# A change to a kernel

A Trainium2 kernel in raw Bass. Each change is traced through the code before it is run; then its result is given, and at the end why.

## The inputs

From the reference program:

~~~python
D_MODEL = 1024
BATCH = 1
SEQ = 256
DEPTH = 1
CHUNK = 64
N_MEM = 256
EPS = 1e-6
SB_HEADS = 8
SB_HEAD_DIM = 64
SB_WIDTH = SB_HEADS * SB_HEAD_DIM
SB_Q_BLOCK = 128
GDN_HEADS = 4
GDN_HEAD_DIM = 128
GDN_WIDTH = GDN_HEADS * GDN_HEAD_DIM
CONV_WIDTH = 4
X_HEADS = 4
X_HEAD_DIM = D_MODEL // X_HEADS
PEER_HEADS = 8
PEER_KEYS = 128
PEER_EXPERTS = PEER_KEYS * PEER_KEYS
PEER_TOPK = 16
PEER_QDIM = 256
PEER_TOKEN_BLOCK = 128
IN_SPLIT_SIZES = (SB_WIDTH, SB_WIDTH, SB_WIDTH, GDN_WIDTH, GDN_WIDTH, GDN_WIDTH, GDN_WIDTH,
                  GDN_HEADS, GDN_HEADS, D_MODEL, D_MODEL)
IN_COLS = 3 * SB_WIDTH + 4 * GDN_WIDTH + 2 * GDN_HEADS + 2 * D_MODEL
GLA_HEADS = 4
GLA_DK = 128
GLA_DV = 128
GLA_LOWRANK = 16
GLA_TAU = 16.0
GLA_QK = GLA_HEADS * GLA_DK
GLA_V = GLA_HEADS * GLA_DV
SGU_GROUPS = 4
SGU_GROUP_DIM = 128
SGU_BLOCK = 128
SGU_W = SGU_GROUPS * SGU_GROUP_DIM
PEER_DKEY = 256
PEER_NKEYS = 128
PEER_EXPERTS_2 = PEER_NKEYS * PEER_NKEYS
def setup_inputs(seed=0):
    out = dict(first_inputs(seed))
    for name, value in second_inputs(seed + 1).items():
        if name != "x":
            out[name + "_2"] = value
    return out
def setup_inputs(seed=0):
    import zlib
    import numpy as np
    out = dict(_drawn_inputs(seed))
    spreads = {}
    factors = {'g_cross': 3.327,
     'g_mem': 2.79,
     'gla_norm_g_2': 67.424,
     'sgu_ln_g_2': 154.462,
     'sgu_ln_b_2': 156.218,
     'sgu_b_2': 74.261,
     'g_peer': 3.065,
     'norm2_g_2': 21.175}
    for name, (base, spread) in spreads.items():
        noise = np.random.default_rng([zlib.crc32(name.encode()), seed]).standard_normal(out[name].shape)
        drawn = base * np.exp(spread * noise) if base else spread * noise
        out[name] = __import__('jax').numpy.asarray(drawn.astype(out[name].dtype))
    for name, factor in factors.items():
        out[name] = (out[name] * factor).astype(out[name].dtype)
    return out
~~~

## The kernel

This version passes the check below. Parts that the changes do not touch are left out, as marked.

~~~python
import itertools
from contextlib import ExitStack
import concourse.bass as bass
from concourse import mybir
ALU = mybir.AluOpType
ACT = mybir.ActivationFunctionType
AX = mybir.AxisListType
F32 = mybir.dt.float32
F32R = mybir.dt.float32r
I32 = mybir.dt.int32
U32 = mybir.dt.uint32
P = 128
S = 256
NT = S // P
# ... lines 15 to 22 left out
SB_HEADS, SB_DIM = 8, 64
SB_W = SB_HEADS * SB_DIM
GH, GD = 4, 128
GW = GH * GD
# ... lines 27 to 29 left out
PH, TOPK, NK = 8, 16, 128
LOWRANK = 16
GLA_TAU = 16.0
# ... lines 33 to 52 left out
        self.sem, self.base, self.n = sem, 0, 0
    def up(self, by=1):
        self.n += by
        return by
    def at(self, k):
        return self.base + k
class Core:
    def __init__(self, nc, ctx):
        self.nc, self.ctx, self.signals, self.names = nc, ctx, {}, {}
# ... lines 62 to 64 left out
        self.ps = ctx.enter_context(nc.psum_tensor("ps", [P, BANKS, BANK], F32))
# ... lines 66 to 69 left out
    def sb(self, name, shape, dt=F32, ctx=None, side=None):
        n = self.names[name] = self.names.get(name, 0) + 1
        name = name if n == 1 else f"{name}_{n}"
        return (ctx or self.ctx).enter_context(self.nc.sbuf_tensor(name, shape, dt, side=side))
    def open_layer(self, reuse=False):
# ... lines 75 to 78 left out
        self.XNT = tuple(self.sb(n, [P, KD, S], F32R, layer) for n in ("XNT_high", "XNT_low"))
# ... lines 80 to 168 left out
        self.K, self.src, self.units, self.dsts = K, src, units, dsts
# ... lines 170 to 175 left out
        K = self.K
        ps, mm = K.ps, K.nc.tensor.matmul
# ... lines 178 to 201 left out
        self.K, self.src, self.units, self.dst = K, src, units, dst
# ... lines 203 to 207 left out
        K = self.K
# ... lines 209 to 222 left out
    def add(self, v):
        u = self.added
        c = self.units[u][1]
        v.wait_ge(self.done.sem, self.base + u + 1)
        self.K.nc.vector.tensor_tensor(self.dst[:, 1, c:c + UNIT_COLS], self.K.ps[:, 6 + u % 2, 0:UNIT_COLS], self.dst[:, 1, c:c + UNIT_COLS],
                                       ALU.add).then_inc(self.out.sem, self.out.up())
        self.added += 1
class Setup:
    def __init__(self, K, A):
        self.K, self.A = K, A
# ... lines 233 to 241 left out
        self.K.nc.gpsimd.affine_select(out=ap, in_=ap, compare_op=op, fill=fillv, base=base, pattern=pattern,
                                       channel_multiplier=channel).then_inc(self.chk.sem, self.chk.up())
    def first(self):
        K, A, nc = self.K, self.A, self.K.nc
        with nc.Block() as block:
            @block.sync
            def _(sp):
                x_in = K.named("x_in")
                sp.dma_start(K.X[:, :, :], A["x"].rearrange("(t p) d -> p t d", p=P)).then_inc(x_in.sem, x_in.up(16))
            @block.gpsimd
            def _(pool):
                self.fill(K.ones[:, :], 1.0)
                self.fill(K.eps[:, :], EPS)
                self.fill(K.ident[:, :], 0.0)
                self.keep(K.ident[:, :], [[-1, P]], 0, 1, ALU.not_equal, 1.0)
# ... lines 257 to 261 left out
    def loads(self, sp):
        K, A = self.K, self.A
# ... lines 264 to 277 left out
    def transposes(self, pe):
        K, nc, ps = self.K, self.K.nc, self.K.ps
        pe.wait_ge(self.params_in.sem, 16 * 7)
        nc.tensor.transpose(ps[:, 6, 0:K.NPROW], K.prow[0:K.NPROW, :], K.ident[0:K.NPROW, 0:K.NPROW])
        for n in range(4):
            last = nc.tensor.transpose(ps[:, 7, n * P:(n + 1) * P], K.sgu_raw[:, n, :], K.ident[:, :])
        last.then_inc(self.params_ps.sem, self.params_ps.up())
    def copies(self, act):
        K, nc, ps = self.K, self.K.nc, self.K.ps
# ... lines 287 to 291 left out
        K, sig = self.K, self.K.named("gate_exp")
        act.wait_ge(self.params_in.sem, 16 * 7)
        K.nc.scalar.activation(K.a_exp[:, :], K.a_log[:, :], ACT.Exp).then_inc(sig.sem, sig.up())
    def constants(self, pool):
        K, chk, fill, keep, g = self.K, self.chk, self.fill, self.keep, self.K.nc.gpsimd
# ... lines 297 to 323 left out
        for b in range(2):
            r = slice(b * CH, (b + 1) * CH)
            for dst, src in ((K.id64, K.ident), (K.up64, K.upper), (K.low64, K.lower)):
# ... lines 327 to 333 left out
def cols_jobs(K, units, src, dst, op, engine, arg=None, scale=1.0):
    out, c = [], 0
    for n in units:
        cols = K.units[n][2]
        for off in range(0, cols, UNIT_COLS):
            k = min(2, (cols - off) // P)
            d, a = dst, arg
            if len(dst.shape) == 3:
                d = dst[:, c:c + k, :]
                a = arg[:, c:c + k, :] if arg is not None else None
            out.append(("T", n, src, off, P, k, d, op, engine, a, scale))
            c += k
    return out
NORM_JOBS = [("N", None, None, 0, 0, 0, None, None, "V", None, 1.0)] * 2 * NT
def rows_jobs(K, units, src, dst, op, engine, scale=1.0, tiles=NT):
    out, c = [], 0
    for n in units:
        cols = K.units[n][2]
        out.append(("R", n, src, 0, cols, tiles, dst[:, 0:tiles, c:c + cols], op, engine, None, scale))
        c += cols
    return out
def stage_project(K, jobs, splits=(), split_waits={}, conv=None, norm_next=False, sigmoid=None, queries=None,
                  norm=None, extra=None, setup=None, ahead=0):
    nc = K.nc
    ps = K.ps
    done, e_act, e_vec, step, wlo, s_hi, s_lo, padded, taps, silu, gate = (K.named(n) for n in (
        "projected", "evacuated_act", "evacuated_vec", "evacuation_step", "weights_low",
        "operand_high", "operand_low", "conv_padded", "conv_taps", "conv_silu", "gate_sigmoid"))
# ... lines 362 to 366 left out
        both = n_at is not None and n_at[0] == n_at[1]
# ... lines 368 to 388 left out
        K.used_at[jobs[j][1]] = done.n + j + 1 - ahead
    merged_at = min((j for j, _i in split_waits), default=0)
    prefetch = last_unit + 1 if queries else min(last_unit + 2, K.load_limit)
    with nc.Block() as block:
# ... lines 393 to 418 left out
        def _(pe):
            for j, (kind, n, src, off, m, k, dst, op, e, arg, scale) in enumerate(jobs):
# ... lines 421 to 426 left out
                if kind == "N":
# ... lines 428 to 430 left out
                    for i in range(4):
                        last = nc.tensor.transpose(ps[:, bank_of(j), i * P:(i + 1) * P],
                                                   n_rows[:, T, (half * 4 + i) * P:(half * 4 + i + 1) * P], K.ident[:, :])
# ... lines 434 to 461 left out
        def _(act):
# ... lines 463 to 472 left out
            if sigmoid is not None:
                nc.scalar.activation(sigmoid, sigmoid, ACT.Sigmoid).then_inc(gate.sem, gate.up())
            for j, (kind, n, src, off, m, k, dst, op, e, arg, scale) in enumerate(jobs):
                if norm and n_at and j == n_at[0]:
                    if norm_arrived:
                        act.wait_ge(norm_arrived.sem, 16)
                    for T in range(1 if both else NT):
                        nc.scalar.activation(K.XN[:, T, :], n_src[:, T, :], ACT.Square, scale=float(D) ** -0.5,
# ... lines 481 to 497 left out
                if e == "A":
                    act.wait_ge(done.sem, done.at(j + 1 - ahead))
                    nc.scalar.activation(dst, bank(j), op, scale=scale).then_inc(e_act.sem, e_act.up())
# ... lines 501 to 511 left out
        def _(v):
# ... lines 513 to 520 left out
            def convolve(c0):
                raw, cv = conv[0], conv[1]
# ... lines 523 to 525 left out
                for j in range(TAPS):
                    for c in range(c0, c0 + 2):
                        tap = K.pcol[:, j * 3 * GH + c:j * 3 * GH + c + 1]
                        if j == 0:
                            nc.vector.tensor_scalar(cv[:, c, :], raw[:, c, j:j + S], tap, None,
                                                    ALU.mult).then_inc(taps.sem, taps.up())
                        else:
                            v.wait_ge(taps.sem, taps.n - 1)
                            nc.vector.scalar_tensor_tensor(out=cv[:, c, :], in0=raw[:, c, j:j + S], scalar=tap,
                                                           in1=cv[:, c, :], op0=ALU.mult,
# ... lines 536 to 538 left out
            for j, (kind, n, src, off, m, k, dst, op, e, arg, scale) in enumerate(jobs):
# ... lines 540 to 566 left out
                if e == "V":
                    v.wait_ge(done.sem, done.at(j + 1 - ahead))
                    if op == "scale":
                        nc.vector.tensor_scalar(dst, bank(j), scale, None, ALU.mult).then_inc(e_vec.sem, e_vec.up())
# ... lines 571 to 574 left out
                    else:
                        if sigmoid is not None:
                            v.wait_ge(gate.sem, gate.at(1))
# ... lines 578 to 588 left out
def stage_stick_breaking(K, qT, kT, v_rows, o_pair, fill):
    nc = K.nc
    ps = K.ps
    G = 4
    NG = SB_HEADS // G
    A, R = G * S, G * (S + P)
# ... lines 595 to 597 left out
    with ExitStack() as ctx, nc.Block() as block:
# ... lines 599 to 668 left out
        def _(act):
# ... lines 670 to 675 left out
            for g in range(NG):
                act.wait_ge(abs_out.sem, abs_out.at(2 * (g + 1)))
                ac.activation(lg[:, g, :], lg[:, g, :], ACT.Exp, scale=-1.0).then_inc(a_step.sem, a_step.up())
# ... lines 679 to 690 left out
            for g in range(NG):
                act.wait_ge(o_ps.sem, o_ps.at(g + 1))
                ac.activation(o_pair[0][:, 2 * g:2 * g + 2, :], ps[:, 2 * g:2 * g + 2, 0:S], ACT.Copy).then_inc(o_out.sem, o_out.up())
        @block.vector
        def _(v):
# ... lines 696 to 698 left out
                    K.low(v, PARTS * (fill.units[1] + 1))
                v.wait_ge(a_step.sem, a_step.at(NG + g + 1))
                for z, l, t in ((wide(g), wide_of(lg, g), wide_of(sp_, g)), (tail(g), tail_of(lg, g), tail_of(sp_, g))):
                    ve.scalar_tensor_tensor(out=t, in0=z, scalar=0.0, in1=l, op0=ALU.max, op1=ALU.add).then_inc(sp_done.sem, sp_done.up())
            K.low(v, PARTS * (fill.units[2] + 1))
            K.low(v, PARTS * (fill.units[3] + 1))
            for g in range(NG):
                v.wait_ge(o_out.sem, o_out.at(g + 1))
                ve.tensor_tensor(o_pair[1][:, 2 * g:2 * g + 2, :], ps[:, 2 * g:2 * g + 2, 0:S],
                                 o_pair[0][:, 2 * g:2 * g + 2, :].bitcast(F32), ALU.subtract).then_inc(o_low.sem, o_low.up())
        @block.gpsimd
        def _(pool):
            def mask(t, g, sem, value, out):
                pool.wait_ge(sem, value)
                w = t[:, g, 0:A].rearrange("p (x s) -> p x s", s=S)[:, :, 0:P]
                for d in (w, t[:, g, A:R].rearrange("p (x s) -> p x s", s=P)):
                    last = nc.gpsimd.affine_select(out=d, in_=d, compare_op=ALU.is_gt, fill=0.0, base=0,
                                                   pattern=[[0, G], [1, P]], channel_multiplier=-1)
                last.then_inc(out.sem, out.up())
            for g in range(NG):
                mask(sp_, g, sp_done.sem, sp_done.at(2 * (g + 1)), sp_masked)
# ... lines 720 to 726 stand in the diff
    NB = NT * GH
    with ExitStack() as ctx, nc.Block() as block:
        def sb(name, shape, dt=F32):
            return K.sb("gd_" + name, shape, dt, ctx)
        def pairs(t):
            return t[:, :, :, :].rearrange("p t h c -> p (t h) c")
        def half(b):
            return slice(b * CH, (b + 1) * CH)
        sq = K.XN.rearrange("p t (h s) -> p (t h) s", s=S)
        osq = K.XN.rearrange("p t (h s) -> p t h s", h=GH)[:, :, :, 0:P]
        kr, vr = sb("kr", [P, NT, GH, P]), sb("vr", [P, NT, GH, P])
        last = fill.units[-1]
        small = sb("small", [P, 16, NT, GH])
        dtx, absx, expx, lnx, soft, g_, gcol, total, egc, ekd, beta_e, eb, beta = (small[:, i, :, :] for i in range(13))
        cd = sb("cd", [P, NT, 2, GH])
        gb = sb("gb", [P, NT, GH, P])
        e_lo, e_up, m_lo, m_up = (sb(n, [P, NT, GH, CH]) for n in ("e_lo", "e_up", "m_lo", "m_up"))
        X_, XT, ZT = (sb(n, [P, NT, GH, CH]) for n in ("X", "XT", "ZT"))
        Q_ = sb("Q", [P, len(LEVELS), NT, GH, CH])
        vb = sb("vb", [P, NT, GH, P])
        kbe, kd = (K.X[:, n, :].rearrange("p (t h c) -> p t h c", t=NT, h=GH) for n in range(2))
        u_ = gb
        wT = vr.rearrange("p t h c -> p (t h c)").rearrange("p (b t h c) -> p b t h c", b=2, t=NT, h=GH)
        states, scaled = kr, vb[:, 0, :, :]
        q_, k_, v_ = (cv[:, GH * n:GH * (n + 1), :] for n in range(3))
        egq, oT = k_, v_
        rows_ps, rows_out, squares, norm_ps, norm_inv, k_n, q_n = (sg(n) for n in (
            "rows_psum", "rows_out", "gd_squares", "gd_norm_psum", "inv_std", "normed", "gd_q_normalised"))
        dt_added, gate_exp, softplus, g_step, g_ready, beta_step, beta_rdy, gb_ready = (sg(n) for n in (
            "decay_logits", "gate_exp", "softplus", "gd_g_step", "gd_g", "gd_beta_step", "gd_beta", "gd_g_spread"))
        cum_ps, gc_ps, gc_all, cum_out, col_exp, diff_rdy, expo, dec, gc_exp = (sg(n) for n in (
            "gd_cum_psum", "gd_cum_chunk_psum", "gd_cum_all_psum", "gd_cum", "cum_exp", "gd_difference", "gd_exponents", "decays", "gd_cum_all_exp"))
        gram_k, gram_q, masks, low_beta, A_rdy, qk_rdy, kt_ps, kt_out = (sg(n) for n in (
            "gd_gram_k", "gd_gram_q", "gd_masked_gram", "gd_low_beta", "gd_A", "gd_qk", "keys_psum", "keys_out"))
        q_lev, x_first, z_ps, z_out, xT_ps, x_ps, xT_out, x_out = (sg(n) for n in (
            "gd_level_A", "gd_first_x_psum", "gd_z_psum", "gd_z", "gd_xT_psum", "gd_x_psum", "gd_xT", "gd_x"))
        rhs, be_rdy, sol_ps, w_ps, sol_out, w_out, qdec = (sg(n) for n in (
            "gd_rhs", "gd_beta_decayed", "gd_solved_psum", "gd_w_psum", "gd_solved", "gd_w", "gd_q_decayed"))
        ws_ps, v_new, kv_ps, scaled_rdy, state, o_ps, o_out = (sg(n) for n in (
# ... lines 766 to 772 stand in the diff
            return c.rearrange("p t h -> p (t h)")
        def bm(mask, n=NB):
            return mask.unsqueeze(1).to_broadcast([P, n, CH])
        def bank8(b):
            return ps[:, b, :].rearrange("p (g c) -> p g c", g=NB)
        def bank4(b):
            return ps[:, b, :].rearrange("p (h c) -> p h c", h=GH)
        def half4(b):
            return ps[:, b, 0:GH * CH].rearrange("p (h c) -> p h c", h=GH)
        @block.sync
        def _(sp):
            K.reload(sp, fill.units[5] + 1)
            sp.wait_ge(w_ps.sem, w_ps.at(1))
            sp.wait_ge(kv_ps.sem, kv_ps.at(NCH - 1))
            sp.dma_start(K.X[:, :, :], x_rows).then_inc(x_in.sem, x_in.up(16))
            K.reload(sp, last + 1)
            sp.wait_ge(x_in.sem, x_in.at(16))
        @block.gpsimd
        def _(pool):
            g = nc.gpsimd
            pool.wait_ge(g_ready.sem, g_ready.at(1))
            g.tensor_copy(gb.rearrange("p t h c -> p (t h) c"), bc(small2(g_), P)).then_inc(gb_ready.sem, gb_ready.up())
            pool.wait_ge(beta_rdy.sem, beta_rdy.at(1))
            g.tensor_tensor(pairs(m_lo), bm(K.low64[:, :]), bc(small2(beta), CH), ALU.mult).then_inc(low_beta.sem, low_beta.up())
            pool.wait_ge(A_rdy.sem, A_rdy.at(1))
            for n in range(1, len(LEVELS)):
                g.tensor_tensor(Q_[:, n, :, :, :].rearrange("p t h c -> p (t h) c"), pairs(e_lo), bm(K.level64[:, n, :]),
                                ALU.mult).then_inc(q_lev.sem, q_lev.up())
            pool.wait_ge(kt_out.sem, kt_out.at(NT))
            pool.wait_ge(col_exp.sem, col_exp.at(3))
            for T in range(NT):
                g.tensor_tensor(kd[:, T, :, :], kr[:, T, :, :], bc(ekd[:, T, :], P), ALU.mult).then_inc(rhs.sem, rhs.up())
# ... lines 805 to 810 stand in the diff
            ve.tensor_scalar(eb, eb, 1.0, None, ALU.add).then_inc(beta_step.sem, beta_step.up())
            v.wait_ge(softplus.sem, softplus.at(1))
            ve.scalar_tensor_tensor(out=soft, in0=dtx, scalar=0.0, in1=lnx, op0=ALU.max,
                                    op1=ALU.add).then_inc(g_step.sem, g_step.up())
            v.wait_ge(g_step.sem, g_step.at(1))
            ve.scalar_tensor_tensor(out=g_, in0=soft, scalar=-1.0, in1=K.a_exp[:, :].unsqueeze(1).to_broadcast([P, NT, GH]),
                                    op0=ALU.mult, op1=ALU.mult).then_inc(g_ready.sem, g_ready.up())
            v.wait_ge(beta_step.sem, beta_step.at(1))
            ve.reciprocal(beta, eb).then_inc(beta_rdy.sem, beta_rdy.up())
            K.low(v, PARTS * (fill.units[4] + 1))
            v.wait_ge(cum_ps.sem, cum_ps.at(1))
            ve.tensor_copy(gcol, ps[:, 1, 0:8].rearrange("p (t h) -> p t h", t=NT)).then_inc(cum_out.sem, cum_out.up())
            ve.tensor_copy(total, ps[:, 1, 8:16].rearrange("p (t h) -> p t h", t=NT)).then_inc(cum_out.sem, cum_out.up())
            v.wait_ge(cum_out.sem, cum_out.at(2))
            ve.tensor_tensor(total, total, gcol, ALU.subtract).then_inc(cum_out.sem, cum_out.up())
            v.wait_ge(gc_ps.sem, gc_ps.at(1))
            ve.tensor_tensor(pairs(e_up), bank8(0), bc(small2(gcol), CH), ALU.subtract).then_inc(diff_rdy.sem, diff_rdy.up())
            v.wait_ge(diff_rdy.sem, diff_rdy.at(1))
            ve.scalar_tensor_tensor(out=pairs(e_lo), in0=pairs(e_up), scalar=-1.0, in1=bm(K.low64[:, :]),
                                    op0=ALU.mult, op1=ALU.mult).then_inc(expo.sem, expo.up())
            v.wait_ge(expo.sem, expo.at(1))
# ... lines 832 to 895 left out
                    v.wait_ge(kv_ps.sem, kv_ps.at(1))
                    v.wait_ge(rhs.sem, rhs.at(6))
                    ve.tensor_copy(states[:, 0, :, :], bank4(5)).then_inc(state.sem, state.up())
                    K.low(v, PARTS * (fill.units[6] + 1))
            v.wait_ge(ws_ps.sem, ws_ps.at(NCH - 1))
            ve.tensor_tensor(u_[half(1), NT - 1, :, :], u_[half(1), NT - 1, :, :], bank4(2)[half(1)],
                             ALU.subtract).then_inc(v_new.sem, v_new.up())
            K.low(v, PARTS * (fill.units[7] + 1))
            for T in range(NT):
                o, tt = oT[:, :, T * P:(T + 1) * P], slice(T * P, (T + 1) * P)
                v.wait_ge(o_sq.sem, o_sq.at(T + 1))
                ve.scalar_tensor_tensor(out=o, in0=o, scalar=K.gdn_gain, in1=gzT[:, :, tt],
                                        op0=ALU.mult, op1=ALU.mult).then_inc(o_gain.sem, o_gain.up())
                v.wait_ge(o_gain.sem, o_gain.at(T + 1))
                v.wait_ge(on_inv.sem, on_inv.at(T + 1))
                ve.tensor_tensor(o, o, osq[:, T, :, :], ALU.mult).then_inc(o_gated.sem, o_gated.up())
                v.wait_ge(o_high.sem, o_high.at(T + 1))
                ve.tensor_tensor(o_pair[1][:, :, tt], o, o_pair[0][:, :, tt].bitcast(F32),
                                 ALU.subtract).then_inc(o_low.sem, o_low.up())
            K.low(v, PARTS * (last + 1) + 1)
        @block.scalar
# ... lines 917 to 924 stand in the diff
            act.wait_ge(gate_exp.sem, gate_exp.at(3))
            ac.activation(lnx, expx, ACT.Ln, bias=1.0).then_inc(softplus.sem, softplus.up())
            for T in range(NT):
                act.wait_ge(rows_ps.sem, rows_ps.at(T + 1))
                ac.activation(vr[:, T, :, :], bank4(4 + T), ACT.Copy).then_inc(rows_out.sem, rows_out.up())
            fill.evacuate(act)
            K.high(act, PARTS * (fill.units[4] + 1))
            act.wait_ge(norm_ps.sem, norm_ps.at(1))
            ac.activation(sq, ps[:, 2:6, :].rearrange("p b (h s) -> p (b h) s", s=S), ACT.Ln,
                          bias=K.eps[:, 0:1]).then_inc(norm_ps.sem, norm_ps.up())
            act.wait_ge(norm_ps.sem, norm_ps.at(2))
            ac.activation(sq, sq, ACT.Exp, scale=-0.5).then_inc(norm_inv.sem, norm_inv.up())
            act.wait_ge(expo.sem, expo.at(1))
            ac.activation(e_lo[:, :, :, :], e_lo[:, :, :, :], ACT.Exp).then_inc(dec.sem, dec.up())
            act.wait_ge(expo.sem, expo.at(2))
            ac.activation(e_up[:, :, :, :], e_up[:, :, :, :], ACT.Exp).then_inc(dec.sem, dec.up())
            act.wait_ge(cum_out.sem, cum_out.at(3))
            ac.activation(egc, gcol, ACT.Exp).then_inc(col_exp.sem, col_exp.up())
            ac.activation(ekd, total, ACT.Exp).then_inc(col_exp.sem, col_exp.up())
            ac.activation(cd[:, :, :, :], ps[:, 1, 16:32].rearrange("p (t n h) -> p t n h", t=NT, n=2),
                          ACT.Exp).then_inc(col_exp.sem, col_exp.up())
# ... lines 946 to 972 left out
            for n in range(NCH):
# ... lines 974 to 977 left out
                    act.wait_ge(o_out.sem, o_out.at(n + 1))
                    ac.activation(osq[:, T, :, :], oT[:, :, T * P:(T + 1) * P], ACT.Square).then_inc(o_sq.sem, o_sq.up())
                if n == 1:
                    ac.activation(gate, gate, ACT.Sigmoid).then_inc(gated.sem, gated.up())
                    fill.evacuate(act)
                    K.high(act, PARTS * (fill.units[7] + 1))
                if n == 2 or n == NCH - 1:
                    t = n // 2 - (n == 2)
                    act.wait_ge(on_ps.sem, on_ps.at(t + 1))
                    ac.activation(osq[:, t, :, :], bank4(1 + 3 * t), ACT.Ln, scale=1.0 / GD,
                                  bias=K.eps[:, 0:1]).then_inc(on_ln.sem, on_ln.up())
                    act.wait_ge(on_ln.sem, on_ln.at(t + 1))
                    ac.activation(osq[:, t, :, :], osq[:, t, :, :], ACT.Exp, scale=-0.5).then_inc(on_inv.sem, on_inv.up())
            for T in range(NT):
                tt = slice(T * P, (T + 1) * P)
                act.wait_ge(o_gated.sem, o_gated.at(T + 1))
                ac.activation(o_pair[0][:, :, tt], oT[:, :, tt], ACT.Copy).then_inc(o_high.sem, o_high.up())
            fill.evacuate(act)
            K.high(act, PARTS * (last + 2))
            fill.evacuate(act)
        @block.tensor
# ... lines 999 to 1004 stand in the diff
                last.then_inc(rows_ps.sem, rows_ps.up())
            fill.matmuls(pe, 2)
            pe.wait_ge(squares.sem, squares.at(1))
            for c in range(2 * GH):
                if c == GH:
                    fill.matmuls(pe, 1)
                    pe.wait_ge(rows_out.sem, rows_out.at(NT))
                last = mm(ps[:, 2 + c // 2, (c % 2) * S:(c % 2 + 1) * S], K.ones[:, :], sq[:, c, :], start=True, stop=True)
            last.then_inc(norm_ps.sem, norm_ps.up())
            pe.wait_ge(g_ready.sem, g_ready.at(1))
            for T in range(NT):
                mm(ps[:, 1, T * GH:(T + 1) * GH], K.upper[:, :], g_[:, T, :], start=True, stop=True)
                mm(ps[:, 1, 8 + T * GH:8 + (T + 1) * GH], K.same[:, :], g_[:, T, :], start=True, stop=True)
                for n in range(2):
                    c = 16 + (2 * T + n) * GH
                    last = mm(ps[:, 1, c:c + GH], K.in_chunk[:, n, :], g_[:, T, :], start=True, stop=True)
            last.then_inc(cum_ps.sem, cum_ps.up())
            fill.matmuls(pe, 1)
            pe.wait_ge(gb_ready.sem, gb_ready.at(1))
            for T in range(NT):
                for h in range(GH):
# ... lines 1026 to 1039 left out
            for T in range(NT):
                for h in range(GH):
                    last = tr(ps[:, 4 + T, h * P:(h + 1) * P], k_[:, h, T * P:(T + 1) * P], K.ident[:, :])
# ... lines 1043 to 1154 left out
def stage_cross_attention(K, qT, kT, v_rows, o_pair, fill):
    nc = K.nc
    ps = K.ps
    sg = K.named
    sc = float(XD) ** -0.5
    f = fill.units
    s_ps, mx, nmx, ex, den, w_rdy, wt_ps, wt_out, o_ps, o_out, o_low = (sg(n) for n in (
        "att_scores", "x_max", "x_neg_max", "softmax_exp", "softmax_inverse_sum", "att_weights", "transposed_psum", "transposed_vec",
        "heads_out_psum", "heads_out", "operand_low"))
    with ExitStack() as ctx, nc.Block() as block:
# ... lines 1165 to 1172 left out
        def _(pe):
# ... lines 1174 to 1183 left out
            def weights(h):
# ... lines 1185 to 1187 left out
                for m in range(NM // P):
                    for T in range(NT):
                        at = (m * NT + T) * P
                        last = nc.tensor.transpose(ps[:, 2 + h % 2, at:at + P], pr[:, h, T, m * P:(m + 1) * P], K.ident[:, :])
# ... lines 1192 to 1212 left out
        def _(v):
# ... lines 1214 to 1228 left out
            def low(h):
                v.wait_ge(o_out.sem, o_out.at(h + 1))
                ve.tensor_tensor(o_pair[1][:, 2 * h:2 * h + 2, :], ps[:, 4 + h % 2, :].rearrange("p (c s) -> p c s", s=S),
                                 o_pair[0][:, 2 * h:2 * h + 2, :].bitcast(F32), ALU.subtract).then_inc(o_low.sem, o_low.up())
# ... lines 1233 to 1252 left out
        def _(act):
            def exponent(h):
                act.wait_ge(nmx.sem, nmx.at(h + 1))
                for T in range(NT):
                    nc.scalar.activation(pr[:, h, T, :], ps[:, h % 2, T * NM:(T + 1) * NM], ACT.Exp, bias=m_[:, h, T:T + 1], scale=sc,
# ... lines 1258 to 1270 left out
            for h in range(XH):
                act.wait_ge(o_ps.sem, o_ps.at(h + 1))
                nc.scalar.activation(o_pair[0][:, 2 * h:2 * h + 2, :], ps[:, 4 + h % 2, :].rearrange("p (c s) -> p c s", s=S),
                                     ACT.Copy).then_inc(o_out.sem, o_out.up())
    K.end_stage()
def stage_gla_sgu(K, qT, kr, vr, rT, alT, suT, sv, ya_pair, yb_pair, fill):
    nc = K.nc
    ps = K.ps
    sg = K.named
    (lo_ps, z_rdy, l_rdy, la_rdy, sfx, kdec, kdr, kv_ps, st, o_ps, o_out, osq, on_ps, on_sd, vs,
     mean, var, lsd, vn_r, mix, y_made, y_high) = (sg(n) for n in (
# ... lines 1282 to 1284 left out
    with ExitStack() as ctx, nc.Block() as block:
        def sb(name, shape, dt=F32):
            return K.sb("gl_" + name, shape, dt, ctx)
        zl, lg, ek = (sb(n, [P, NT, GW]) for n in ("z", "lg", "ek"))
        kd = lg
        dc = sb("dc", [P, NT, GH, 2])
        St = sb("S", [P, NCH, GH, P])
# ... lines 1292 to 1345 left out
        def _(v):
# ... lines 1347 to 1349 left out
            ve.tensor_tensor(zl[:, :, :], ps[:, 0:NT, :], K.bgate[:, :].unsqueeze(1).to_broadcast([P, NT, GW]),
# ... lines 1351 to 1353 left out
            ve.tensor_scalar(mu[:, :], mu[:, :], 1.0 / GW, None, ALU.mult).then_inc(vs.sem, vs.up())
            v.wait_ge(vs.sem, vs.n)
            ve.tensor_tensor(sv[:, :, :], sv[:, :, :], mu[:, :].unsqueeze(2).to_broadcast([P, NT, GW]),
# ... lines 1357 to 1385 left out
            ve.tensor_tensor(vn[:, :, :], vn[:, :, :], K.ln_b[:, :].unsqueeze(1).to_broadcast([P, NT, GW]),
# ... lines 1387 to 1408 left out
        def _(act):
# ... lines 1410 to 1414 left out
            ac.activation(lg[:, :, :], lg[:, :, :], ACT.Exp, scale=-1.0).then_inc(l_rdy.sem, l_rdy.up())
# ... lines 1416 to 1420 left out
            ac.activation(ek[:, :, :], ps[:, 2:4, :], ACT.Exp, scale=1.0 / GLA_TAU).then_inc(kdec.sem, kdec.up())
            ac.activation(dc[:, :, :, :], ps[:, 4, 0:16].rearrange("p (t h n) -> p t h n", t=NT, h=GH), ACT.Exp,
                          scale=1.0 / GLA_TAU).then_inc(kdec.sem, kdec.up())
# ... lines 1424 to 1429 left out
            ac.activation(sd[:, :], vv[:, :], ACT.Sqrt, scale=1.0 / GW, bias=K.eps[:, 0:1]).then_inc(lsd.sem, lsd.up())
# ... lines 1431 to 1439 left out
            ac.activation(sq[:, :, :], ps[:, 3:5, :].rearrange("p b (h s) -> p (b h) s", s=S), ACT.Ln,
                          scale=1.0 / GD, bias=K.eps[:, 0:1]).then_inc(on_sd.sem, on_sd.up())
            act.wait_ge(on_sd.sem, on_sd.at(1))
            ac.activation(sq[:, :, :], sq[:, :, :], ACT.Exp, scale=-0.5).then_inc(on_sd.sem, on_sd.up())
# ... lines 1444 to 1450 left out
def stage_peer(K, rows, sk, nkeys, sk_dma, table_u, table_v, gelu, after, second, queries, out=None, unit=None):
    nc = K.nc
    ps = K.ps
    sg = K.named
# ... lines 1455 to 1459 left out
    sq_act, std, inv, normed, t_ps, t_act, t_vec = (sg(n) for n in (
        "mean_square_act", "std", "inv_std", "normed", "transposed_psum", "transposed_act", "transposed_vec"))
    sk_ps, sk_out = sg("keys_psum"), sg("keys_out")
    q_out, s_ps, s_out = (sg("key_" + n) for n in ("query", "scores", "scores_out"))
    q_ps, wlo = sg("heads_out_psum"), sg("weights_low")
    u_used, pe_used, vec_used = sg("u_used"), sg("v_used_pe"), sg("v_used_vec")
    u_in = [sg(f"u_in{g}") for g in range(RING)]
    v_in = [sg(f"v_in{g}") for g in range(VRING)]
    tk, picked = sg("topk_step"), sg("experts_picked")
    g_exp, g_inv, act_r, wts, dia, out_r, ready, x_ps = (sg(n) for n in (
        "softmax_exp", "softmax_inverse_sum", "ex_activated", "ex_weights", "diagonals", "ex_added", "ex_table_ready", "ex_tokens_in_psum"))
    with ExitStack() as ctx, nc.Block() as block:
        def sb(name, shape, dt=F32):
            return K.sb("ex_" + name, shape, dt, ctx)
# ... lines 1474 to 1491 left out
        stored = sg("stored")
        diag = sb("diag", [P, DIAGS, P])
        gate, gsum, ginv = sb("gate", [P, 2, TOPK]), sb("gsum", [P, 2]), sb("ginv", [P, 2])
        hidden, active, weight = (sb(n, [P, 2, TOPK]) for n in ("hidden", "active", "weight"))
        c1 = cand[:, :, :].rearrange("p a b -> p (a b)")
        c2 = cand2[:, :, :].rearrange("p a b -> p (a b)")
# ... lines 1498 to 1501 left out
        def square(act, T, k):
# ... lines 1503 to 1508 left out
            nc.scalar.activation(rows_out[:, T, :], rows_in[:, T, :], ACT.Square, scale=float(D) ** -0.5,
# ... lines 1510 to 1512 left out
        def scaled(v, T, k):
# ... lines 1514 to 1518 left out
            v.wait_ge(sg(f"gain_in{n % GAIN_SLOTS}").sem, 16 * (n // GAIN_SLOTS + 1))
# ... lines 1520 to 1596 left out
        def _(v):
            ve = nc.vector
            def top_k(g, part):
# ... lines 1600 to 1627 left out
                elif part == 3:
# ... lines 1629 to 1633 left out
                    ve.match_replace(c2, bv[:, 0:8], c1, NEG).then_inc(tk.sem, 1)
                elif part == 4:
                    after(15)
                    ve.max(bv[:, 8:16], c2).then_inc(tk.sem, 1)
                    after(16)
                    ve.max_index(bp[:, 8:16], bv[:, 8:16], c2).then_inc(tk.sem, 1)
# ... lines 1640 to 1666 left out
            def first_picks():
                hs = scores[:, 0, 0:2 * NK].rearrange("p (a n) -> p a n", a=2)
                n = EARLY
                sums = c2[:, 0:n * n]
# ... lines 1671 to 1706 left out
            def normalise(T):
                v.wait_ge(std.sem, std.at(T + 1))
                ve.reciprocal(iv[:, T:T + 1], sd[:, T:T + 1]).then_inc(inv.sem, inv.up())
                if T == 0:
                    v.wait_ge(sg(f"gain_in{gain_slot}").sem, 16 * gain_load)
# ... lines 1712 to 1718 left out
            def weigh(g):
# ... lines 1720 to 1725 left out
                ve.scalar_tensor_tensor(out=weight[:, g % 2, :], in0=active[:, g % 2, :], scalar=ginv[:, g % 2:g % 2 + 1],
                                        in1=gate[:, g % 2, :], op0=ALU.mult, op1=ALU.mult).then_inc(wts.sem, 1)
# ... lines 1728 to 1731 left out
            def first_low(half):
                v.wait_ge(t_act.sem, t_act.at(NT + half + 1))
                hi, lo = (x[:, half * 4:half * 4 + 4, 0:P] for x in K.XNT)
# ... lines 1735 to 1796 left out
        def _(act):
# ... lines 1798 to 1811 left out
            def gate_exp(g):
                act.wait_ge(tk.sem, tk.at(TK_EARLY + TK_STEPS * g + TK_SHIFTED))
                nc.scalar.activation(gate[:, g % 2, :], shifted[:, g % SHIFTS, :], ACT.Exp,
# ... lines 1815 to 1818 left out
            def first_square(T):
                if T:
                    act.wait_ge(second.out.sem, second.out.at(len(second.units)))
                nc.scalar.activation(K.XN[:, T, :], K.X[:, T, :], ACT.Square, scale=float(D) ** -0.5,
# ... lines 1823 to 1856 left out
            for g in range(HEADS):
# ... lines 1858 to 1860 left out
                for s in range(TOPK):
# ... lines 1862 to 1873 left out
                    nc.scalar.activation(diag[:, n % DIAGS, :], K.ident[:, :], ACT.Copy,
                                         scale=weight[:, g % 2, s:s + 1]).then_inc(dia.sem, 1)
# ... lines 1876 to 1880 left out
            if unit:
                act.wait_ge(pe_used.sem, pe_used.at(on_tensor(more_tensor) + 1))
                act.wait_ge(vec_used.sem, vec_used.at(before_on_vector(more_vector) + 1))
                for half in range(2):
                    act.wait_ge(second.done.sem, second.base + len(second.units) + half + 1)
                    nc.scalar.activation(K.XNT[0][:, half * 4:half * 4 + 4, 0:P],
# ... lines 1887 to 1936 left out
        def _(pe):
# ... lines 1938 to 1965 left out
            def keys(b):
# ... lines 1967 to 1972 left out
                for n in range(4 * b, min(4 * b + 4, nkeys)):
                    last = nc.tensor.transpose(ps[:, key_bank(b), (n % 4) * P:(n % 4 + 1) * P], sk[:, n, :], K.ident[:, :])
                last.then_inc(sk_ps.sem, sk_ps.up())
            def columns(T):
# ... lines 1977 to 1979 left out
                for half in range(2):
                    for k in range(4):
                        last = nc.tensor.transpose(ps[:, 2 * NT + 2 * T + half, k * P:(k + 1) * P],
                                                   K.XN[:, T, (half * 4 + k) * P:(half * 4 + k + 1) * P], K.ident[:, :])
                    last.then_inc(t_ps.sem, t_ps.up())
            def first_columns():
                pe.wait_ge(normed.sem, normed.at(NT + after))
                for half in range(2):
                    for k in range(4):
                        last = nc.tensor.transpose(ps[:, 2 * NT + half, k * P:(k + 1) * P],
                                                   K.X[:, 0, (half * 4 + k) * P:(half * 4 + k + 1) * P], K.ident[:, :])
                    last.then_inc(second.done.sem, second.done.up())
            def first_product():
# ... lines 1993 to 1995 left out
                for i in range(KD // PARTS):
                    for p, (w, x) in enumerate(((hi, K.XNT[0]), (hi, K.XNT[1]), (lo, K.XNT[0]))):
# ... lines 1998 to 2048 left out
    K.gains_used = first_gain + 1 + after
    K.end_stage()
def program(nc, A, out):
    with ExitStack() as root:
        K = Core(nc, root)
        sb = K.sb
        K.X = sb("X", [P, NT, D])
        K.XN = sb("XN", [P, NT, D])
        K.wring = sb("wring", [P, RAW, UNIT])
        K.gain = sb("gain", [P, GAIN_SLOTS, D])
        K.ident, K.ones, K.neg_ones, K.neg_tri, K.upper, K.lower, K.same = (
            sb(name, [P, P]) for name in ("ident", "ones", "neg_ones", "neg_tri", "upper", "lower", "same"))
        K.in_chunk = sb("in_chunk", [P, 2, P])
        K.id64, K.up64, K.low64 = (sb(name, [P, CH]) for name in ("id64", "up64", "low64"))
        K.level64 = sb("level64", [P, len(LEVELS), CH])
        K.eps, K.unread = sb("eps", [P, 1]), sb("unread", [P, 1])
        K.iota16i, K.iota16 = sb("iota16i", [P, TOPK], I32), sb("iota16", [P, TOPK])
        K.NPROW = TAPS * 3 * GH + 1 + GH
        K.prow, K.pcol = sb("prow", [64, P]), sb("pcol", [P, 64])
        K.gdn_gain = K.pcol[:, TAPS * 3 * GH:TAPS * 3 * GH + 1]
        K.gla_gain = K.pcol[:, TAPS * 3 * GH + 1:K.NPROW]
        K.wgu = sb("wgu", [LOWRANK, GW])
        K.a_log, K.a_exp, K.dt_bias = sb("a_log", [P, GH]), sb("a_exp", [P, GH]), sb("dt_bias", [P, GH])
        K.sgu_wT = sb("sgu_wT", [P, GH, P])
        K.gains = [A[n] for n in ("g_mix", "g_mem", "g_cross", "g_peer", "g_final", "norm1_g", "norm2_g", "final_g")]
        W1, W2 = A["w_in"], A["w_in_2"]
# ... lines 2075 to 2081 stand in the diff
        u_ckv, u_cq, u_co = add(A["w_ckv"], 0, 2 * D), add(A["w_cq"], 0, D), add(A["w_co"], 0, D)
        u_co += K.repeat_units(u_co[0:2])
        u_k2, u_q2, u_v2, u_r2 = (add(W2, n * GW, GW) for n in (1, 0, 2, 3))
        u_al, u_su, u_sv = add(W2, 4 * GW, P, P), add(W2, 4 * GW + LOWRANK, GW), add(W2, 5 * GW + LOWRANK, GW)
        u_gate2 = add(W2, gates2, GW) + add(W2, gates2 + D, D) + add(W2, gates2 + GW, GW)
        u_up2 = add(A["w_branch_a"], 0, D, BANK), add(A["w_branch_b"], 0, D, BANK)
        u_out2 = add(A["w_out"], 0, D)
        u_out2 += K.repeat_units(u_out2[0:2])
        K.load_limit = u_k2[0]
        layer = K.open_layer()
        setup = Setup(K, A)
        setup.first()
        def split_pair(name, chunks, ctx):
            return sb(name + "_high", [P, chunks, S], F32R, ctx), sb(name + "_low", [P, chunks, S], F32R, ctx)
        def second_tile(units):
            return SecondTile(K, K.XNT, [(units[n], UNIT_COLS * (n % RAW)) for n in (2, 3, 4, 5)], K.X)
        def merge(ups, out_units, pa, pb, gA, gB, queries=None, norm=None, extra=None):
            with ExitStack() as c:
                pm = K.XNT if queries else split_pair("merged", KD, c)
                jobs = cols_jobs(K, ups[0], pa, gA, "mul", "V")
                jobs += cols_jobs(K, ups[1], pb, gA, "mul_add", "V", arg=gB)
                n, pairs = len(jobs), KD // 2
                out = rows_jobs(K, out_units[0:RAW], pm, K.X, "add", "V", tiles=1 if queries else NT)
                if norm:
                    norm = norm[:3] + ((2, n + 1), None) + norm[3:]
                    out[2:2] = NORM_JOBS
                jobs += out
                splits = [(gA[:, 2 * j:2 * j + 2, :], pm[0][:, 2 * j:2 * j + 2, :], pm[1][:, 2 * j:2 * j + 2, :], pairs + j + 1)
                          for j in range(pairs)]
                stage_project(K, jobs, splits, {(n, 2 * j): j + 1 for j in range(pairs)}, norm_next=queries is not None,
                              sigmoid=gB, queries=queries, norm=norm, extra=extra)
        with ExitStack() as c:
            gates = sb("gates", [P, 2 * KD, S], ctx=c)
            gA, gB = gates[:, 0:KD, :], gates[:, KD:2 * KD, :]
# ... lines 2116 to 2122 stand in the diff
                    sv_ = sb("sb_v", [P, 4, S], ctx=c3)
                    sv_r = sv_[:, :, :].rearrange("p a b -> p (a b)").rearrange("p (t n) -> p t n", t=NT)
                    with ExitStack() as c4:
                        raw = sb("raw", [P, 3 * GH, S + TAPS - 1], ctx=c4)
                        K.sgu_raw, K.level = sb("sgu_raw", [P, GH, P], ctx=c4), sb("level", [P, len(LEVELS), P], ctx=c4)
                        jobs = cols_jobs(K, u_conv, K.XNT, raw[:, :, TAPS - 1:], "scale", "V")
                        parts = [2 * NT + j for j in (1, 3, 5, 7, 9, 11)]
                        jobs += cols_jobs(K, u_sb[0:2], K.XNT, sq_, ACT.Copy, "A", scale=float(SB_DIM) ** -0.5)
# ... lines 2131 to 2137 stand in the diff
                    stage_stick_breaking(K, sq_, sk_, sv_r, o_sb, fill)
                stage_delta_rule(K, cv, gz, ba, o_g, fill, gA, A["x"].rearrange("(t p) d -> p t d", p=P))
            sk_dma, mem_in, rows_dma = K.named("keys_in"), K.named("mem_in"), K.named("second_rows_in")
            keys, first_keys, mem_rows, mem_pair, rows1, rows2 = (ExitStack() for _n in range(6))
            sk2 = sb("sk2", [P, 2, P], ctx=keys, side="right")
            sk1 = sb("sk1", [P, 2 * PH, P], ctx=first_keys, side="right")
            mem = sb("mem", [P, NT, D], ctx=mem_rows, side="right")
            memT = tuple(sb(n, [P, KD, S], F32R, mem_pair, "right") for n in ("memT_high", "memT_low"))
            def loads(sp):
                sp.dma_start(mem[:, :, :], A["mem"].rearrange("(t p) d -> p t d", p=P)).then_inc(mem_in.sem, mem_in.up(16))
                sp.dma_start(sk1[:, :, :], A["peer_subkeys"].rearrange("c n d -> n c d")).then_inc(sk_dma.sem, sk_dma.up(16))
                for i, n in enumerate(("peer_k1", "peer_k2")):
                    sp.dma_start(sk2[:, i, :], A[n]).then_inc(sk_dma.sem, sk_dma.up(16))
            merge(u_up1, u_mix, o_sb, o_g, gA, gB, norm=(mem, mem, memT, mem_in), extra=loads)
        with ExitStack() as c:
            c.enter_context(keys)
            c.enter_context(rows2)
            with ExitStack() as c2:
                qT, kT = sb("xa_q", [P, KD, S], ctx=c2), sb("xa_k", [P, KD, S], ctx=c2)
                vr = mem
                jobs = cols_jobs(K, u_ckv[0:4], memT, kT, ACT.Copy, "A")
                jobs += rows_jobs(K, u_ckv[4:8], memT, vr, "scale", "V")
                jobs[3:3] = NORM_JOBS
                stage_project(K, jobs, norm=(K.X, K.XN, K.XNT, (0, 0), None, None))
                mem_pair.close()
                pair = K.XNT
                fill = Filler(K, K.XNT, u_cq, [qT[:, 2 * h:2 * h + 2, :] for h in range(XH)])
# ... lines 2165 to 2167 left out
                stage_project(K, rows_jobs(K, u_co[0:RAW], pair, K.X, "add", "V", tiles=1), norm_next=True,
# ... lines 2169 to 2176 left out
            with ExitStack() as c2:
                K.bgate, K.ln_g, K.ln_b, K.sgu_bias = (sb(n, [P, GW], ctx=c2) for n in ("bgate", "ln_g", "ln_b", "sgu_bias"))
# ... lines 2179 to 2182 left out
                gates = sb("gates2", [P, 2 * KD, S], ctx=c2)
                gA, gB = gates[:, 0:KD, :], gates[:, KD:2 * KD, :]
                ya, yb = split_pair("ya", GH, c2), split_pair("yb", GH, c2)
                with ExitStack() as c3:
                    q2, r2, su = (sb("g2_" + n, [P, GH, S], ctx=c3) for n in ("q", "r", "su"))
                    k2, v2, sv = (sb("g2_" + n, [P, NT, GW], ctx=c3) for n in ("k", "v", "sv"))
                    al = sb("g2_al", [LOWRANK, S], ctx=c3)
                    second_half = tuple(x[:, :, P:2 * P] for x in K.XNT)
                    jobs = rows_jobs(K, u_k2[0:1], K.XNT, k2, "scale", "V", tiles=1)
                    jobs += rows_jobs(K, u_k2[0:1], second_half, k2[:, 1:2, :], "scale", "V", tiles=1)
                    jobs += rows_jobs(K, u_k2[1:2], K.XNT, k2[:, :, UNIT_COLS:2 * UNIT_COLS], "scale", "V")
                    jobs += cols_jobs(K, u_q2, K.XNT, q2, "scale", "V", scale=float(GD) ** -0.5)
                    jobs += rows_jobs(K, u_v2, K.XNT, v2, "scale", "V")
                    jobs += cols_jobs(K, u_r2, K.XNT, r2, ACT.Silu, "A")
                    jobs += cols_jobs(K, u_al, K.XNT, al[:, :], "scale", "V")
                    jobs += cols_jobs(K, u_su, K.XNT, su, ACT.Gelu_apprx_tanh, "A")
                    jobs += rows_jobs(K, u_sv, K.XNT, sv, ACT.Gelu_apprx_tanh, "A")
                    jobs += cols_jobs(K, u_gate2[0:2], K.XNT, gA[:, 0:4, :], ACT.Sigmoid, "A")
                    stage_project(K, NORM_JOBS + jobs, norm=(K.X, K.XN, K.XNT, None, 2 * NT + 1, None), extra=second_rows, ahead=2)
                    fill = Filler(K, K.XNT, u_gate2[2:8], [gates[:, c:c + 2, :] for c in (8, 10, 12, 14, 4, 6)])
# ... lines 2203 to 2209 left out
_SHAPES = {
    "x": (S, D), "mem": (NM, D), "g_mix": (D,), "w_in": (D, 3 * SB_W + 4 * GW + 2 * GH + 2 * D),
    "gdn_conv": (TAPS, 3 * GW), "gdn_a_log": (GH,), "gdn_dt_bias": (GH,), "gdn_norm_g": (GD,),
    "w_sb_up": (SB_W, D), "w_gdn_up": (GW, D), "w_mix_out": (D, D), "g_cross": (D,), "g_mem": (D,),
    "w_cq": (D, D), "w_ckv": (D, 2 * D), "w_co": (D, D), "g_peer": (D,), "w_pq": (D, 2 * D),
    "peer_subkeys": (2 * PH, NK, P), "peer_u": (NK * NK, D), "peer_v": (NK * NK, D), "g_final": (D,),
    "norm1_g_2": (D,), "w_in_2": (D, 6 * GW + LOWRANK + 2 * D), "w_gate_up_2": (LOWRANK, GW), "b_gate_2": (GW,),
    "gla_norm_g_2": (GW,), "sgu_ln_g_2": (GW,), "sgu_ln_b_2": (GW,), "sgu_w_2": (GH, P, P), "sgu_b_2": (GH, P),
    "w_branch_a_2": (GW, D), "w_branch_b_2": (GW, D), "w_out_2": (D, D), "norm2_g_2": (D,),
# ... lines 2219 to 2236 left out
~~~

## The check

Each version is built for the chip and then run in the instruction-level simulator with its race detector on. The run must end, and the outputs must be finite and agree with the reference within bounds. A version can fail by a data race, a semaphore race, a deadlock, NaN or inf, wrong values, a read of memory that it has not written, or a refusal by the build. The simulator fills memory that was never written with NaN and refuses most reads of bytes that still belong to an earlier tile. The race detector takes semaphore waits and drains, with what follows from them, as order. Queue order serves between TensorE's matmuls and transposes, except in the row-tile case below; on another engine it does not order a compute instruction's write after an earlier compute instruction's read, whatever the distance. It also counts as data races, when nothing orders them, two engines on one PSUM bank and 32-partition quadrant, reads included; two matmuls from different row tiles of one tiling mode into one bank and quadrant; and two Pool instructions in which different Q7 cores both read or both write the same 16 partitions, the cores being counted from each operand's start partition. A wait on an engine's compute instruction covers its earlier compute instructions. Most reads of SBUF or PSUM bytes last written under another tensor's name are refused, padding included.

## Change 1, to the kernel above

~~~diff
--- before.py
+++ after.py
@@ -720,7 +720,7 @@
             for g in range(NG):
                 mask(aw, g, v_exp.sem, v_exp.at(2 * (g + 1)), masked)
     K.end_stage()
-def stage_delta_rule(K, cv, gzT, ba, o_pair, fill, gate, x_rows):
+def stage_delta_rule(K, cv, gzT, baT, o_pair, fill, gate, x_rows):
     nc = K.nc
     ps = K.ps
     sg = K.named
@@ -766,7 +766,8 @@
             "gd_ws_psum", "gd_v_new", "kv_psum", "gd_state_scaled", "state", "heads_out_psum", "heads_out"))
         o_sq, on_ps, on_ln, on_inv, o_gain, o_gated, o_high, o_low = (sg(n) for n in (
             "heads_squares", "heads_norm_psum", "gd_o_norm_ln", "heads_norm_inverse", "gd_o_gain", "gated_out", "operand_high", "operand_low"))
-        gated, x_in = sg("gate_sigmoid"), sg("x_in")
+        gated, x_in, ba_ps = sg("gate_sigmoid"), sg("x_in"), sg("gd_gates_psum")
+        ba = ps[:, 1, 64:64 + 2 * GH * NT].rearrange("p (t c) -> p t c", t=NT)
         def bc(col, w):
             return col.unsqueeze(len(col.shape)).to_broadcast(list(col.shape) + [w])
         def small2(c):
@@ -805,6 +806,7 @@
         @block.vector
         def _(v):
             ve = nc.vector
+            v.wait_ge(ba_ps.sem, ba_ps.at(1))
             ve.tensor_tensor(dtx, ba[:, :, GH:2 * GH], K.dt_bias[:, :].unsqueeze(1).to_broadcast([P, NT, GH]),
                              ALU.add).then_inc(dt_added.sem, dt_added.up())
             v.wait_ge(gate_exp.sem, gate_exp.at(3))
@@ -917,8 +919,8 @@
         def _(act):
             ac = nc.scalar
             ac.activation(sq, cv[:, 0:2 * GH, :], ACT.Square).then_inc(squares.sem, squares.up())
+            act.wait_ge(dt_added.sem, dt_added.at(1))
             ac.activation(eb, ba[:, :, 0:GH], ACT.Exp, scale=-1.0).then_inc(gate_exp.sem, gate_exp.up())
-            act.wait_ge(dt_added.sem, dt_added.at(1))
             ac.activation(absx, dtx, ACT.Abs).then_inc(gate_exp.sem, gate_exp.up())
             act.wait_ge(gate_exp.sem, gate_exp.at(2))
             ac.activation(expx, absx, ACT.Exp, scale=-1.0).then_inc(gate_exp.sem, gate_exp.up())
@@ -999,6 +1001,9 @@
         def _(pe):
             mm = nc.tensor.matmul
             tr = nc.tensor.transpose
+            for T in range(NT):
+                last = tr(ba[:, T, :], baT[:, T * P:(T + 1) * P], K.ident[0:2 * GH, 0:2 * GH])
+            last.then_inc(ba_ps.sem, ba_ps.up())
             for T in range(NT):
                 for h in range(GH):
                     last = tr(ps[:, 4 + T, h * P:(h + 1) * P], v_[:, h, T * P:(T + 1) * P], K.ident[:, :])
@@ -2075,7 +2080,7 @@
         gates1 = 3 * SB_W + 4 * GW + 2 * GH
         gates2 = 4 * GW + LOWRANK + 2 * GW
         add = K.add_units
-        u_conv, u_sb, u_gz, u_ba = add(W1, 3 * SB_W, 3 * GW), add(W1, 0, 3 * SB_W), add(W1, 3 * SB_W + 3 * GW, GW), add(W1, 3 * SB_W + 4 * GW, 2 * GH)
+        u_conv, u_sb, u_gz, u_ba = add(W1, 3 * SB_W, 3 * GW), add(W1, 0, 3 * SB_W), add(W1, 3 * SB_W + 3 * GW, GW), add(W1, 3 * SB_W + 4 * GW, P, P)
         u_gate1 = add(W1, gates1, 2 * D)
         u_up1 = add(A["w_sb_up"], 0, D, BANK), add(A["w_gdn_up"], 0, D, BANK)
         u_mix = add(A["w_mix_out"], 0, D)
@@ -2116,7 +2121,7 @@
             o_sb, o_g = split_pair("o_sb", GH, c), split_pair("o_g", GH, c)
             with ExitStack() as c2:
                 gz = sb("gzT", [P, GH, S], ctx=c2)
-                ba = sb("ba", [P, NT, 2 * GH], ctx=c2)
+                ba = sb("baT", [2 * GH, S], ctx=c2)
                 cv = sb("cv", [P, 3 * GH, S], ctx=c2)
                 with ExitStack() as c3:
                     sq_, sk_ = (K.XN[:, T, :].rearrange("p (c s) -> p c s", s=S) for T in range(NT))
@@ -2131,7 +2136,7 @@
                         jobs += cols_jobs(K, u_sb[2:4], K.XNT, sk_, ACT.Copy, "A")
                         jobs += rows_jobs(K, u_sb[4:6], K.XNT, sv_r, ACT.Copy, "A")
                         jobs += cols_jobs(K, u_gz, K.XNT, gz, ACT.Silu, "A")
-                        jobs += rows_jobs(K, u_ba, K.XNT, ba, "scale", "V")
+                        jobs += cols_jobs(K, u_ba, K.XNT, ba[:, :], "scale", "V")
                         stage_project(K, NORM_JOBS + jobs, conv=(raw, cv, parts), setup=setup,
                                       norm=(K.X, K.XN, K.XNT, (0, 0), 2 * NT, K.named("x_in")))
                     fill = Filler(K, K.XNT, u_gate1, [gates[:, 2 * u:2 * u + 2, :] for u in range(KD)])
~~~

### Trace

1. The diff in order.
 - The `stage_delta_rule` parameter becomes `baT`.
 - Signal `ba_ps` ("gd_gates_psum") is added, and `ba` becomes a view of PSUM bank 1, columns 64 to 79, shape [128, 2, 8].
 - The vector block waits `ba_ps` at 1 before `dtx`.
 - The scalar block moves its `dt_added` wait ahead of `eb`.
 - The tensor block gains two transposes of `baT` into `ba` and one increment.
 - `u_ba` becomes one unit of 128 columns.
 - SBUF `ba` [P, NT, 8] becomes `baT` [8, S].
 - The projection job changes from `rows_jobs` to `cols_jobs`.

2. Weight columns. The new load starts at 3*512 + 4*512 = 3584 and takes 128 columns, ending at 3712. `w_in` has 3584 + 8 + 2048 = 5640 columns, so it stays in bounds. Columns 8 to 127 belong to the gates; they are finite and only feed output rows 8 to 127. The form `add(..., P, P)` is also used for `u_al`, where 16 useful columns sit in a 128-column unit. The unit count stays at one, so `fill.units` and the `last_unit` arithmetic see the same sequence.

3. Job shape. `cols_jobs` with cols = 128 runs one trip: off = 0, k = min(2, 128 // 128) = 1. `dst` is 2-D, so `d = dst`, giving ("T", n, XNT, 0, 128, 1, baT[:, :], "scale", "V", None, 1.0). `rows_jobs` also produced one job, so the job count and bank rotation keep their parity. Does the evacuation cut the bank to 8 partitions? The definition of `bank(j)` is left out. The `al` job, a [16, 256] destination with the same kind, m, k, op and engine, takes the same path, so a 2-D destination with fewer than 128 partitions is a served form. Nothing printed ties it to the number 16, though the cut itself is unseen.

4. First read of `baT`. The evacuation `tensor_scalar(dst, bank(j), scale, ...)` writes all 8 x 256 elements under the name `baT`. The allocation is in `c2`, which stays open across `stage_stick_breaking` and `stage_delta_rule`, so no later tensor takes its bytes. The project block and the stick-breaking block both end before the transposes. The first read is therefore of written, ordered bytes.

5. Transposes. For T = 0, input `baT[:, 0:128]` is [8, 128], identity is [8, 8], output `ba[:, 0, :]` is [128, 8] in bank 1 columns 64 to 71. T = 1 takes tokens 128 to 255 into columns 72 to 79. The partition is the token within the tile and the free index is the gate column, exactly the old layout: 0 to 3 for beta, 4 to 7 for the decay logit. All are fp32, and the input starts at partition 0, where `baT` starts. Both inputs start at partition 0, which puts both transposes in one row tile, so queue order serves. `K.prow[0:NPROW, :]` with a cut identity is the same kind of operand. TensorE reads SBUF and writes PSUM, which is legal.

6. The increment. `last.then_inc(ba_ps.sem, ...)` sits on the second transpose. The Trainium skill states that matmuls complete in program order, so value 1 covers both. The name is new and has one incrementing instruction, so no other increment can meet this wait. The following v transposes target banks 4 and 5 and rebind `last` before `rows_ps`, so that count stays one per T.

7. Vector read. `v.wait_ge(ba_ps.sem, ba_ps.at(1))` precedes `dtx`. Its operands are one PSUM tensor [128, 2, 4] and the SBUF `dt_bias` broadcast, within the one-PSUM-input limit. The output is in `small`.

8. Scalar read. `eb` reads bank 1 without waiting on `ba_ps`. Is it ordered? `act.wait_ge(dt_added.sem, dt_added.at(1))` now comes first, and `dt_added` comes from `dtx`, which follows `ba_ps`. So `eb` follows both the transposes and the vector read. Were the wait left below `eb`, the two engines could meet on bank 1; the moved line removes that.

9. Counts on `gate_exp`. `eb` brings 1, `absx` 2, and `expx` waits 2 and brings 3. `absx` needs `dtx`, already waited for. `lnx` waits 3. The vector engine waits 3 before `eb + 1` and before `soft`. All agree with the old values.

10. Reuse of bank 1. PE next writes bank 1 in the cumulative products after `g_ready.at(1)`. `g_` follows `g_step`, which follows `softplus`, which follows `gate_exp` at 3, which covers `eb`; `dtx` is earlier on the vector chain. Both readers are finished. Columns 0 to 31 are used there, disjoint from 64 to 79, and clearing written bits does not alter data. Before that point the printed PE work uses banks 4 and 5, norm banks 2 to 5, and filler banks 6 and 7 by `6 + u % 2`. Bank 1 has no other early visitor in the printed lines.

11. Deadlock. PE's new transposes wait on nothing in this stage, so `ba_ps` rises. Vector then makes `dtx`, and scalar proceeds after `squares`. `squares` is issued before the moved wait, so PE's `squares` wait does not depend on it. No cycle forms.

12. Space. The old `ba` took 2 * 8 * 4 = 64 bytes per partition, and `baT` takes 256 * 4 = 1024, a growth of 960 bytes. The total cannot be formed because the split-weight buffers and `RAW` are left out. One more named signal is added, and the allocation in `named` is left out too. Neither growth is large.

13. Other users of `ba`. The printed reads are only `dtx` and `eb`. No DMA or GpSimd instruction printed touches the PSUM view; `gb` and `m_lo` use `g_` and `beta` in SBUF.

14. Weighing. The riskiest new access is the scalar read of bank 1 for `eb`, beside the vector read and the PE writes. It is closed by the moved `dt_added` wait ahead of it and by `g_ready` behind it. Remaining doubt lies in the unseen partition cut of `bank(j)` and in unseen SBUF room. The forecast is that the version passes.

Verdict before the run: it passes the check (chance of passing: 85 in 100).

### Result

The version passed the check.

## Why change 1 passed

A near version failed with a data race:

~~~text
PsumBankConflict: PSUM bank conflict (core 0): Activation READ(ps) and the earlier DVE READ(ps) both use PSUM bank 1, partitions 0-31, and nothing orders them: the earlier instruction is DVE instruction #108 and engine Activation is only synchronized with DVE instructions through #107.
Prior Instruction I-1675 : DVE TensorTensor wait:S[gd_gates_psum]>=1 out=[dt.float32@gd_small_set:[[128, 128], [1, 8]]] in=[dt.float32@ps_set+580:[[4096, 128], [8, 2], [1, 4]], dt.float32@dt_bias_set:[[4, 128], [0, 2], [1, 4]]] op=AluOpType.add  update:S[decay_logits]++1
[cut]
~~~

From that version to this one:

~~~diff
--- before.py
+++ after.py
@@ -920,7 +920,6 @@
             ac = nc.scalar
             ac.activation(sq, cv[:, 0:2 * GH, :], ACT.Square).then_inc(squares.sem, squares.up())
-            act.wait_ge(ba_ps.sem, ba_ps.at(1))
+            act.wait_ge(dt_added.sem, dt_added.at(1))
             ac.activation(eb, ba[:, :, 0:GH], ACT.Exp, scale=-1.0).then_inc(gate_exp.sem, gate_exp.up())
-            act.wait_ge(dt_added.sem, dt_added.at(1))
             ac.activation(absx, dtx, ACT.Abs).then_inc(gate_exp.sem, gate_exp.up())
             act.wait_ge(gate_exp.sem, gate_exp.at(2))
~~~

`ba` is now a view of PSUM bank 1 instead of an SBUF tensor, and two engines read it: VectorE for `dtx` from `ba[:, :, GH:2 * GH]`, ScalarE for `eb` from `ba[:, :, 0:GH]`. The columns are disjoint, but the bank and quadrants are shared. By the check's rule, two engines on one bank and 32-partition quadrant need an order even when both only read. The PSUM page of the Trainium skill reports the same collision for reads on trn2.

The near version waited `ba_ps.at(1)` on ScalarE. That orders the read after the transposes only, while VectorE waits on the same value. The message shows this: DVE instruction #108 waits `S[gd_gates_psum]>=1`, reads `ps_set+580` (512 + 64 + 4, the decay half), and ScalarE is synchronized only through #107.

In this version `act.wait_ge(dt_added.sem, dt_added.at(1))` stands before `eb`. `dt_added` is raised by the `dtx` instruction itself, which waited for `ba_ps`, so one wait gives transposes, then VectorE read, then ScalarE read. The next TensorE writes to bank 1 that are printed wait for `g_ready`. That signal follows `softplus` and so `gate_exp` at 3, and is therefore behind both reads. `sq` is issued before the moved wait, and the transposes wait for nothing printed, so no cycle forms.

The trace in hindsight. The forecast was right. Step 8 decided it: it asked whether `eb` may read bank 1 without `ba_ps` and closed on the moved `dt_added` wait. It also foresaw the near version's conflict. Step 10 has one attribution that the printed lines do not support: "filler banks 6 and 7 by `6 + u % 2`". That printed line is in the `add` method that writes `self.dst` and serves `SecondTile`; the bank lines of `Filler` are left out, so this part was a guess. Step 3 rested on the left-out `bank(j)`, and step 12 on left-out sizes. The pass settles, for the simulator, the cut to 8 partitions, the SBUF room and the absence of a bank 1 clash with the filler. Nothing printed comes from a run on a chip.

To carry over. When a tensor that two engines read moves from SBUF into a PSUM bank, check that the readers are ordered against each other, not only each after the TensorE write, even where their columns are disjoint.
